# A change to a kernel

A Trainium2 kernel in raw Bass. Each change is traced through the code before it is run; then its result is given, and at the end why.

## The inputs

From the reference program:

~~~python
D_MODEL = 2048
BATCH = 1
SEQ = 256
DEPTH = 2
HEAD_DIM = 128
ATTN_WIDTH = D_MODEL // 2
N_HEADS_A = ATTN_WIDTH // HEAD_DIM
IDX_HEADS = 16
IDX_DIM = 64
INDEX_TOPK = 256
Q_BLOCK = 128
REL_BUCKETS = 32
REL_MAX_DIST = 128
CONV_CH = D_MODEL // 2
CONV_WIDTH = 31
POOL_WINDOWS = (2, 4, 8, 16)
POOL_GROUPS = len(POOL_WINDOWS)
POOL_CH = D_MODEL // POOL_GROUPS
N_GROUPS = 4
EXPERTS_PER_GROUP = 4
N_EXPERTS = N_GROUPS * EXPERTS_PER_GROUP
EXPERT_FF = D_MODEL // 4
INNER_TOPK = 2
IN_SPLITS = (ATTN_WIDTH, HEAD_DIM, HEAD_DIM, IDX_HEADS * IDX_DIM, IDX_DIM, IDX_HEADS, 2 * CONV_CH)
IN_WIDTH = sum(IN_SPLITS)
MIX_WIDTH = ATTN_WIDTH + CONV_CH
N_EVEN = (DEPTH + 1) // 2
N_ODD = DEPTH // 2
NORM_EPS = 1e-6
kernel_name = "dsa_conformer_pool_hmoe_hybrid"
_drawn_inputs = setup_inputs
def setup_inputs(seed: int = 0) -> dict:
    key = jax.random.key(seed)
    ks = jax.random.split(key, 24)
    def nrm(k, shape, scale):
        return jax.random.normal(k, shape, jnp.float32) * scale
    def gain(k, shape):
        return 1.0 + 0.05 * jax.random.normal(k, shape, jnp.float32)
    return {
        "x": nrm(ks[0], (BATCH, SEQ, D_MODEL), 1.0),
        "rel_bias": nrm(ks[1], (REL_BUCKETS, N_HEADS_A), 0.5),
        "mix_norm_e": gain(ks[2], (N_EVEN, D_MODEL)),
        "w_in_e": nrm(ks[3], (N_EVEN, D_MODEL, IN_WIDTH), D_MODEL ** -0.5),
        "q_norm_e": gain(ks[4], (N_EVEN, HEAD_DIM)),
        "k_norm_e": gain(ks[5], (N_EVEN, HEAD_DIM)),
        "conv_w_e": nrm(ks[6], (N_EVEN, CONV_WIDTH, CONV_CH), CONV_WIDTH ** -0.5),
        "conv_b_e": nrm(ks[7], (N_EVEN, CONV_CH), 0.02),
        "conv_ln_g_e": gain(ks[8], (N_EVEN, CONV_CH)),
        "conv_ln_b_e": nrm(ks[9], (N_EVEN, CONV_CH), 0.02),
        "w_out_e": nrm(ks[10], (N_EVEN, MIX_WIDTH, D_MODEL), MIX_WIDTH ** -0.5),
        "mix_norm_o": gain(ks[11], (N_ODD, D_MODEL)),
        "pool_w_o": nrm(ks[12], (N_ODD, POOL_GROUPS, POOL_CH, POOL_CH), POOL_CH ** -0.5),
        "pool_scale_o": gain(ks[13], (N_ODD, D_MODEL)),
        "ffn_norm": gain(ks[14], (DEPTH, D_MODEL)),
        "router_group_w": nrm(ks[15], (DEPTH, D_MODEL, N_GROUPS), D_MODEL ** -0.5),
        "router_group_b": nrm(ks[16], (DEPTH, N_GROUPS), 0.01),
        "router_expert_w": nrm(ks[17], (DEPTH, D_MODEL, N_EXPERTS), D_MODEL ** -0.5),
        "router_expert_b": nrm(ks[18], (DEPTH, N_EXPERTS), 0.01),
        "w_gate": nrm(ks[19], (DEPTH, N_EXPERTS, D_MODEL, EXPERT_FF), D_MODEL ** -0.5),
        "w_up": nrm(ks[20], (DEPTH, N_EXPERTS, D_MODEL, EXPERT_FF), D_MODEL ** -0.5),
        "w_down": nrm(ks[21], (DEPTH, N_EXPERTS, EXPERT_FF, D_MODEL), EXPERT_FF ** -0.5),
    }
def setup_inputs(seed=0):
    import zlib
    import numpy as np
    out = dict(_drawn_inputs(seed))
    spreads = {}
    factors = {'q_norm_e': 2.822,
     'k_norm_e': 2.755,
     'conv_ln_b_e': 3.107,
     'router_group_b': 3.613,
     'router_expert_b': 4.706}
    for name, (base, spread) in spreads.items():
        noise = np.random.default_rng([zlib.crc32(name.encode()), seed]).standard_normal(out[name].shape)
        drawn = base * np.exp(spread * noise) if base else spread * noise
        out[name] = __import__('jax').numpy.asarray(drawn.astype(out[name].dtype))
    for name, factor in factors.items():
        out[name] = (out[name] * factor).astype(out[name].dtype)
    return out
~~~

## The kernel

This version passes the check below. Parts that the changes do not touch are left out, as marked.

~~~python
from contextlib import ExitStack
import numpy as np
import concourse.bass as bass
from concourse import mybir
ALU = mybir.AluOpType
ACT = mybir.ActivationFunctionType
F32 = mybir.dt.float32
I32 = mybir.dt.int32
F32R = mybir.dt.float32r
X = mybir.AxisListType.X
P = 128
D = 2048
SEQ = 256
NT = SEQ // P
KC = D // P
HEADS, HD = 8, 128
# ... lines 17 to 20 left out
CC = CCH // P
PAD = TAPS - 1
WINDOWS = (2, 4, 8, 16)
NG, EPG = 4, 4
# ... lines 25 to 33 left out
IK0 = 2304
GA0 = 2384
# ... lines 36 to 42 stand in the diff
ROUND = NG * EPG * 12
PASS_BLOCKS = EPG * 12
# ... lines 45 to 50 left out
V_CB, V_LG, V_LB, V_QN, V_KN = 0, CC, 2 * CC, 3 * CC, 3 * CC + 1
# ... lines 52 to 65 left out
JOBS = mixer0_jobs()
JOB_AT = {name: i for i, (name, _) in enumerate(JOBS)}
BANKS = dict(JOBS)
# ... lines 69 to 73 left out
def owner_before(name, bank):
    before = [n for n, banks in JOBS[:JOB_AT[name]] if bank in banks]
# ... lines 76 to 81 left out
def build(nc, a):
    x_in, out = a["x"], a["out"]
    ctx = ExitStack()
    with ctx:
        def sb(name, shape, dt=F32):
            return ctx.enter_context(nc.sbuf_tensor(name, shape, dt))
        def sem(name):
            return ctx.enter_context(nc.semaphore(name))
        x_sb = sb("x_sb", [P, NT, D])
        xn = sb("xn", [P, NT * D])
        split_hi = sb("split_hi", [P, SPLITS, HALF], F32R)
        split_lo = sb("split_lo", [P, SPLITS, HALF], F32R)
        cat = sb("cat", [P, 4 * D], F32R)
        ring = sb("ring", [P, RING, BLK])
# ... lines 96 to 108 stand in the diff
        before = const_sb[:, P:2 * P]
        slot_no = const_sb[:, 2 * P:3 * P]
# ... lines 111 to 117 stand in the diff
            assert at + n <= WORK, (at, n)
            flat = work[:, at:at + n]
            if len(shape) == 2:
                flat = flat.rearrange("p (a b) -> p a b", b=shape[1])
# ... lines 122 to 127 stand in the diff
        conv, o = cut(o, CC, SEQ)
        iqT, o = cut(o, CC, SEQ)
        ikT, o = cut(o, SEQ)
        kT, o = cut(o, SEQ)
        v_sb, o = cut(o, NT, P)
        k_sb, o = cut(o, NT, P)
# ... lines 134 to 140 stand in the diff
        ksq, o = cut(o, 8)
        hsq, o = cut(o, NT, HEADS)
        hms, o = cut(o, NT, HEADS)
        hrs, o = cut(o, NT, HEADS)
# ... lines 145 to 152 stand in the diff
        mean_sb = il_relu[:, 0, 0:SEQ]
        rvar = top8[:, 0, 0:NT]
# ... lines 155 to 163 stand in the diff
            return [cat[:, at + i * a * b:at + (i + 1) * a * b].rearrange("p (a b) -> p a b", b=b) for i in range(2)]
        hT = cat_cut(0, KC, SEQ)
        convT = cat_cut(0, CC, SEQ)
        attnT = cat_cut(2 * D, HEADS, SEQ)
        dT = cat_cut(0, KC, SEQ)
# ... lines 169 to 181 stand in the diff
        pick, o3 = cut(o3, NT, P)
        comb_now, o3 = cut(o3, NT, EPG)
        comb_slot, o3 = cut(o3, EPG)
        lgt, o3 = cut(o3, NT, 20)
# ... lines 186 to 200 left out
        assert o3 <= GAIN_AT
        vec_rows = conv.rearrange("p a b -> p (a b)")[:, 0:3 * P].rearrange("p (a b) -> p a b", a=3)
        one_hot = conv.rearrange("p a b -> p (a b)")[0:BUCKETS, 512:1024]
        rel_sb = conv.rearrange("p a b -> p (a b)")[0:BUCKETS, 1024:1024 + HEADS]
        bias_row = conv.rearrange("p a b -> p (a b)")[0:HEADS, 1536:2048]
        npass_i = sb("npass_i", [P, 4], I32)
        ps = ctx.enter_context(nc.psum_tensor("ps", [P, 8, 512], F32))
        bias_dram = nc.dram_tensor("bias_dram", [HEADS, 512], F32, kind="Internal").ap()
        DVE_CHUNKS = ((0, 1), (4, 5))
        POOL_CHUNKS, SHARED_CHUNKS = (3, 2), (6, 7)
# ... lines 211 to 220 stand in the diff
        x_stored = sem("x_stored")
        down_started = sem("down_started")
# ... lines 223 to 229 left out
        xn_done = sem("xn_done")
        xT_done = sem("xT_done")
        xT_out = sem("xT_out")
# ... lines 233 to 266 left out
        mixer_in = [sem(f"mixer_in{s}") for s in range(RING)]
# ... lines 268 to 276 left out
        gain_in = sem("gain_in")
# ... lines 278 to 284 left out
        for l in range(2):
            moe.append({n: sem(f"{n}_{l}") for n in (
# ... lines 287 to 290 left out
            moe[l]["in"] = [sem(f"moe_in{l}_{s}") for s in range(RING)]
# ... lines 292 to 296 left out
        def kvi_block(kq):
            def parts(slot):
                out = []
                for h in range(2):
                    rows = slice(4 * kq + 2 * h, 4 * kq + 2 * h + 2)
                    mid, end = h * HALF + 2 * KVW, h * HALF + 2 * (KVW + IKW)
# ... lines 303 to 327 left out
        def unit_done(eng, l, p, e, kind):
            eng.wait_ge(moe[l]["used"], p * (2 * PASS_BLOCKS) + (8 * (UNITS.index((e, kind)) + 1) + SPLITS))
        def moe_slot(l, j):
            return (MOE0[l] + j) % RING
        def wait_for_job(eng, name):
            if name in STREAM_END:
                eng.wait_ge(mixer_used, STREAM_END[name])
            else:
                eng.wait_ge(job_done, job_number(name))
# ... lines 337 to 339 left out
        def emptied(name):
# ... lines 341 to 343 left out
            return {"a": (u_done, i + 1), "g": (th_done, i + 1), "flip": (bias_out, 1), "kvi": (k_scaled, 2), "iq": (iq_out, i + 1),
                    "kT": (kT_out, 1), "il": (relu_done, i + 1), "q": (qn_done, 2 * i + 2), "qT": (qT_out, i + 1),
# ... lines 346 to 351 stand in the diff
            for t in range(NT):
                sp.dma_start(x_sb[:, t, :], x_in[0, t * P:(t + 1) * P, :]).then_inc(x_loaded[t], 16)
            sp.dma_start(gain, a["mix_norm_e"].partition_broadcast(P)).then_inc(gain_in, 16)
            def small_loads():
                for dst, name in ((rel_sb, "rel_bias"), (one_hot, "one_hot")):
                    sp.dma_start(dst, a[name]).then_inc(rows_in, 16)
                row = lambda name, n: a[name][0].rearrange("(c p) -> c p", p=P)
                for at, src, n in ((V_CB, row("conv_b_e", CC), CC), (V_LG, row("conv_ln_g_e", CC), CC),
                                   (V_LB, row("conv_ln_b_e", CC), CC), (V_QN, a["q_norm_e"], 1),
                                   (V_KN, a["k_norm_e"], 1)):
                    sp.dma_start(vec_rows[at:at + n, 0, :], src).then_inc(rows_in, 16)
# ... lines 363 to 377 stand in the diff
                    small_loads()
                if b >= RING:
                    sp.wait_ge(mixer_lo, 2 * (b - RING + 1))
                for dst, src in parts(s):
                    sp.dma_start(dst, src).then_inc(mixer_in[s], 16)
            def load_moe(l, g, j):
                sp.dma_start(ring[:, moe_slot(l, j):moe_slot(l, j) + 1, :], moe_source(l, g, j)) \
                    .then_inc(moe[l]["in"][moe_slot(l, j)], 16)
            def stream_round(l, base):
                split = moe[l]["lo"]
                with sp.Fori(0, NG - 1) as g:
                    for j in range(RING, PASS_BLOCKS):
                        sp.wait_ge(split, g * (2 * PASS_BLOCKS) + 2 * (base + j - RING + 1))
                        if UNITS[j // 4] == (0, "d") and j % 4 == 0:
                            sp.sem_inc(down_started, 1)
                        load_moe(l, g, j)
                    for j in range(RING):
                        sp.wait_ge(split, g * (2 * PASS_BLOCKS) + 2 * (base + PASS_BLOCKS + j - RING + 1))
                        load_moe(l, g + 1, j)
                for j in range(RING, PASS_BLOCKS):
                    sp.wait_ge(split, 2 * ((NG - 1) * PASS_BLOCKS + base + j - RING + 1))
                    load_moe(l, NG - 1, j)
            for l in range(2):
                for j in range(RING):
                    owner = MOE0[l] + j - RING
                    if l == 0:
                        sp.wait_ge(mixer_lo, 2 * (owner + 1))
                    elif owner < POOL0:
                        sp.wait_ge(moe[0]["lo"], splits_more + 2 * (owner - MOE0[0] + 1))
                    else:
                        sp.wait_ge(pool_lo, 2 * (owner - POOL0 + 1))
                    load_moe(l, 0, j)
                stream_round(l, 0)
                sp.wait_ge(moe[l]["route_done"], 1)
                more = sp.value_load(npass_i[0:1, 2 * l + 1:2 * l + 2], min_val=0, max_val=NG)
                with sp.If(more > 0):
                    for j in range(RING):
                        sp.wait_ge(moe[l]["lo"], 2 * (ROUND + j - RING + 1))
                        load_moe(l, 0, j)
                    stream_round(l, ROUND)
                if l == 0:
                    splits_more = more * (2 * PASS_BLOCKS)
                    for g in range(NG):
                        sp.wait_ge(moe[0]["lo"], splits_more + 2 * (ROUND - RING + g + 1))
# ... lines 422 to 424 left out
                else:
                    for i in range(8):
                        t, b = i // 4, i % 4
                        sp.wait_ge(moe[1]["x_moved"], more * 8 + (8 * (NG - 1) + i + 2))
                        cols = slice(b * 512, (b + 1) * 512)
                        sp.dma_start(out[0, t * P:(t + 1) * P, cols], x_sb[:, t, cols]).then_inc(x_stored, 16)
            sp.wait_ge(x_stored, 16 * 8)
        @block.gpsimd
        def _(pool):
            def root(i):
                pool.wait_ge(sq_done, NT * (i + 1))
                nc.gpsimd.tensor_scalar(meansq[:, i], sumsq[:, i], 1.0 / D, EPS, ALU.mult, ALU.add) \
                    .then_inc(ms_done, 1)
                pool.wait_ge(ms_done, i + 1)
                nc.gpsimd.tensor_tensor(rstd[:, i], meansq[:, i], minus_half[:, 0:NT], ALU.pow) \
                    .then_inc(rstd_done, 1)
            def head_root(n, dst, tmp, src, width):
                nc.gpsimd.tensor_scalar(tmp, src, 1.0 / HD, EPS, ALU.mult, ALU.add).then_inc(head_ms, 1)
                pool.wait_ge(head_ms, n + 1)
                nc.gpsimd.tensor_tensor(dst, tmp, minus_half[:, 0:width], ALU.pow).then_inc(head_rs, 1)
# ... lines 445 to 447 left out
            def step(ins):
                ins.then_inc(pool_step, 1)
# ... lines 450 to 456 stand in the diff
                for w in range(first, last):
                    if w + 1 < last:
                        if w > first:
                            pool.wait_ge(pool_step, steps[0])
# ... lines 461 to 467 stand in the diff
            pool.wait_ge(vec_out, 1)
            for i in range(2):
                convolve(POOL_CHUNKS[0], 16 * i, (16, TAPS)[i])
                for t in range(NT):
                    pool.wait_ge(hsq_done, NT * i + t + 1)
                    heads = slice(4 * i, 4 * i + 4)
                    head_root(1 + NT * i + t, hrs[:, t, heads], hms[:, t, heads], hsq[:, t, heads], 4)
            convolve(POOL_CHUNKS[1], 0, TAPS)
            for n in range(SHARED_TAPS):
# ... lines 477 to 480 left out
                before = conv[:, c, :] if w else vec_sb[:, V_CB + c:V_CB + c + 1].to_broadcast([P, SEQ])
                step(nc.gpsimd.tensor_tensor(conv[:, c, :], products[n % 4], before, ALU.add))
            pool.wait_ge(ln_step, 4)
            nc.gpsimd.tensor_tensor(rstd_conv, rvar, minus_half[:, 0:NT], ALU.pow).then_inc(ln_pool, 1)
            def add_passes(l):
# ... lines 486 to 488 left out
                with pool.Fori(1, n) as p:
                    for i in range(8):
                        t, b = i // 4, i % 4
                        pool.wait_ge(m["staged"], (p - 1) * 8 + (i + 1))
                        cols = x_sb[:, t, b * 512:(b + 1) * 512]
                        nc.gpsimd.tensor_tensor(cols, stage[:, i % STAGES, :], cols, ALU.add).then_inc(m["x_moved"], 1)
# ... lines 495 to 500 left out
        def _(act):
# ... lines 502 to 511 left out
            def load_gain(i, row):
                act.wait_ge(xn_done, NT * i)
                act.dma_start(gain, row.partition_broadcast(P)).then_inc(gain_in, 16)
# ... lines 515 to 518 left out
            def split_to(end):
                for u in range(at[0], end):
                    b, n = u // 2, 2 * (KVW + IKW) if u // 2 in kvi_at else HALF
                    if u % 2 == 0:
                        act.wait_ge(mixer_in[b % RING], mixer_landed(b))
                    if u >= SPLITS:
                        act.wait_ge(mixer_used, u - SPLITS + 1)
                    copy(split_hi[:, u % SPLITS, 0:n], raw_half(b % RING, u % 2, n)).then_inc(mixer_hi, 1)
                at[0] = end
            def split_past(name, more):
                split_to(STREAM_END[name] + more)
# ... lines 530 to 541 left out
            copy(bias_row, ps[0:HEADS, 3, :]).then_inc(vec_out, 1)
# ... lines 543 to 555 left out
            act.dma_start(bias_up, bass.AP(tensor=bias_dram.tensor, offset=0,
                                           ap=[[1, P], [512, HEADS], [1, SEQ]])).then_inc(bias_loaded, 16)
# ... lines 558 to 570 left out
            copy(bias_sb.rearrange("p h s -> p (h s)"), ps[:, 2:6, :].rearrange("p b n -> p (b n)")).then_inc(bias_out, 1)
            split_past("iq1", 1)
            iq_copy(1)
            for i in range(12):
# ... lines 575 to 578 left out
                nc.scalar.activation(il_relu[:, i % 2, :], ps[:, BANKS[f"il{i}"][0], :], ACT.Relu).then_inc(relu_done, 1)
# ... lines 580 to 594 left out
            for i in range(4):
# ... lines 596 to 598 left out
                wait_job(f"qT{i}")
# ... lines 600 to 615 left out
            for i in range(6):
# ... lines 617 to 619 left out
                dst = pT0[:, i * 512:(i + 1) * 512] if i < 2 else pT1[:, (i - 2) // 2, (i % 2) * 512:(i % 2) * 512 + 512]
                copy(dst, ps[:, BANKS[f"pT{i}"][0], :]).then_inc(pT_out, 1)
# ... lines 622 to 631 left out
            for n in range(SHARED_TAPS):
                c, w = SHARED_CHUNKS[n % 2], n // 2
                if n >= len(products):
                    act.wait_ge(pool_step, POOL_STEPS + n - len(products) + 1)
                copy(products[n % 4], uT[:, c, w:w + SEQ], cw_sb[:, w * CC + c:w * CC + c + 1]).then_inc(tap_made, 1)
# ... lines 637 to 639 left out
            for h in range(2):
                act.wait_ge(ln_step, 2 + h)
                half = slice(4 * h, 4 * h + 4)
                nc.scalar.activation(vsq[:, half, :], conv[:, half, :], ACT.Square).then_inc(squared, 1)
            split_past("wa3", 4)
            def hi_of_conv(j):
                act.wait_ge(conv_done, j + 1)
                copy(convT[0][:, 2 * j:2 * j + 2, :], conv[:, 2 * j:2 * j + 2, :]).then_inc(conv_hi, 1)
            for j in range(4):
                act.wait_ge(ln_step, 5 + j)
                for c in (2 * j, 2 * j + 1):
                    last = nc.scalar.activation(conv[:, c, :], conv[:, c, :], ACT.Identity,
# ... lines 652 to 654 left out
                nc.scalar.activation(th_conv[:, 2 * j:2 * j + 2, :], conv[:, 2 * j:2 * j + 2, :], ACT.Tanh) \
# ... lines 656 to 659 left out
            load_gain(1, a["ffn_norm"][0:1, :])
            split_to(STREAM_END["wc3"])
# ... lines 662 to 667 stand in the diff
                    copy(hT32[:, 4 * kq:4 * kq + 4, t * P:(t + 1) * P], ps[:, q, :].rearrange("p (k s) -> p k s", k=4)) \
                        .then_inc(xT_out, 1)
                def split(p, first, last):
                    for u in range(first, last):
                        if u % 2 == 0:
                            act.wait_ge(m["in"][moe_slot(l, u // 2)],
                                        p * (16 * PASS_BLOCKS // RING) + 16 * (u // 2 // RING + 1))
# ... lines 675 to 679 left out
                act.wait_ge(m["exp_in"], 2)
                nc.scalar.activation(ex_e, el, ACT.Exp).then_inc(m["exp_out"], 1)
# ... lines 682 to 689 stand in the diff
                        .then_inc(m["slots_hi"], 1)
                for q in range(4):
# ... lines 692 to 695 left out
                def one_pass(p, first_pass=False):
# ... lines 697 to 706 left out
                    for u in range(4, 19):
                        split(p, u, u + 1)
                        if not first_pass and u - 3 in SCATTER_AT:
# ... lines 710 to 713 left out
                            if i >= STAGES:
                                act.wait_ge(m["x_moved"], (p - 1) * 8 + (i - STAGES + 2))
                            copy(stage[:, i % STAGES, :], ps[:, BANK_Y + i % 4, :]).then_inc(m["staged"], 1)
# ... lines 717 to 740 left out
                    one_pass(p)
                unit_done(act, l, more + (NG - 1), EPG - 1, "d")
# ... lines 743 to 754 stand in the diff
                    act.wait_ge(mix_done, 2 * (u // 2 - 1))
                copy(split_hi[:, u % SPLITS, :], raw_half((POOL0 + u // 2) % RING, u % 2)).then_inc(pool_hi, 1)
            moe_act(1)
        @block.vector
        def _(dve):
            tt = nc.vector.tensor_tensor
            ts = nc.vector.tensor_scalar
            stt = nc.vector.scalar_tensor_tensor
            nc.vector.memset(minus_half[:], -0.5)
# ... lines 764 to 768 left out
            def norm(i, permuted):
                if i:
                    dve.wait_ge(x_ready, i)
                else:
# ... lines 773 to 785 stand in the diff
                    stt(out=dst, in0=src, scalar=rstd[:, i, t:t + 1], in1=by, op0=ALU.mult, op1=ALU.mult).then_inc(xn_done, 1)
            def low(dst, full, hi):
                return tt(dst, full, hi.bitcast(F32), ALU.subtract)
            def split_channels():
                for q in range(8):
                    t, kq = q // 4, q % 4
                    at = (slice(None), slice(4 * kq, 4 * kq + 4), slice(t * P, (t + 1) * P))
                    dve.wait_ge(normed_hi, q + 1)
                    low(hT[1][at], ps[:, q, :].rearrange("p (k s) -> p k s", k=4), hT[0][at]).then_inc(xT_out, 1)
            def turned_channels(n):
                for q in range(1, 8, 2):
                    t, kq = q // 4, q % 4
                    dve.wait_ge(xT_done, 8 * n + q + 1)
                    nc.vector.tensor_copy(hT32[:, 4 * kq:4 * kq + 4, t * P:(t + 1) * P],
# ... lines 800 to 805 left out
            def convolve(first, last):
                for n in range(first, last):
# ... lines 808 to 812 left out
                    else:
                        dve.wait_ge(conv_step, n - 1)
                        stt(out=conv[:, c, :], in0=uT[:, c, w:w + SEQ], scalar=tap, in1=conv[:, c, :],
                            op0=ALU.mult, op1=ALU.add).then_inc(conv_step, 1)
# ... lines 817 to 828 left out
            def split_past(name, more, taps=0):
                split_to(STREAM_END[name] + more, taps)
            def gated_input(i):
# ... lines 832 to 834 left out
                stt(out=uT[:, 4 * i:4 * i + 4, PAD:PAD + SEQ], in0=th_glu, scalar=1.0,
                    in1=ps[:, first:first + 2, :].rearrange("p b (c s) -> p (b c) s", s=SEQ),
                    op0=ALU.add, op1=ALU.mult).then_inc(u_done, 1)
                dve.wait_ge(u_done, i + 1)
            def normalise_q(i):
                for t in range(NT):
                    dve.wait_ge(qsq_done, NT * i + t + 1)
                    nc.vector.tensor_reduce(hsq[:, t, 4 * i:4 * i + 4],
                                            qn[:, t, 512 * i:512 * i + 512].rearrange("p (h d) -> p h d", h=4),
                                            X, ALU.add).then_inc(hsq_done, 1)
# ... lines 845 to 853 left out
            for t in range(NT):
                ts(k_sb[:, t, :], ps[:, t, 0:P], ksq[:, 4 + t:5 + t], None, ALU.mult).then_inc(k_scaled, 1)
# ... lines 856 to 875 left out
            for r in range(TOPK // 8):
# ... lines 877 to 879 left out
                for t in range(NT):
                    S = (t + 1) * P
                    src = picked if r else score
                    if r:
                        dve.wait_ge(topk_step, n - 2)
                    nc.vector.max(top8[:, t, :], src[:, t, 0:S]).then_inc(topk_step, 1)
                    n += 1
                    dve.wait_ge(topk_step, n)
                    nc.vector.match_replace(picked[:, t, 0:S], top8[:, t, :], src[:, t, 0:S], TAKEN).then_inc(topk_step, 1)
# ... lines 889 to 895 left out
            for t in range(NT):
                S = (t + 1) * P
                stt(out=picked[:, t, 0:S], in0=picked[:, t, 0:S], scalar=NEG, in1=causal[:, SEQ - S:SEQ],
                    op0=ALU.add, op1=ALU.add).then_inc(topk_step, 1)
            split_past("q0", 1)
            dve.wait_ge(topk_step, n + 4)
            for t, (dst, src) in enumerate(((logits0, bias_sb[:, :, P:SEQ]), (bias_sb, bias_sb))):
                S = (t + 1) * P
                tt(dst, src, picked[:, t, 0:S].unsqueeze(1).to_broadcast([P, HEADS, S]), ALU.add).then_inc(logit_step, 1)
# ... lines 905 to 913 left out
            for t, (flat, lg) in enumerate(((flat0, logits0), (flat1, bias_sb))):
                wait_job(f"lg{t}")
                first, end = BANKS[f"lg{t}"][0], BANKS[f"lg{t}"][-1] + 1
                src = ps[:, first:end, :].rearrange("p b n -> p (b n)")
                stt(out=flat, in0=src, scalar=HD ** -0.5, in1=flat, op0=ALU.mult, op1=ALU.add).then_inc(logit_step, 1)
# ... lines 919 to 938 left out
            def add_x(n, t, bank):
                cols = x_sb[:, t, n * 512:(n + 1) * 512]
                tt(cols, ps[:, bank, :], cols, ALU.add).then_inc(x_added, 1)
# ... lines 942 to 945 left out
            for n in range(3):
                split_past(f"wa{n}", 2, 4)
                add_job(f"wa{n}")
            split_past("wa3", 0, 4)
            convolve(at[1], DVE_TAPS)
            wait_job("mean")
            ts(mean_sb, ps[:, BANKS["mean"][0], 0:SEQ], 1.0 / CCH, None, ALU.mult).then_inc(ln_step, 1)
            dve.wait_ge(ln_step, 1)
# ... lines 954 to 967 stand in the diff
                two = conv[:, 2 * j:2 * j + 2, :]
                tt(two, two, ps[:, BANKS["rstd"][0], 0:SEQ].unsqueeze(1).to_broadcast([P, 2, SEQ]), ALU.mult).then_inc(ln_step, 1)
            def silu(j):
                dve.wait_ge(th_conv_done, j + 1)
                two = conv[:, 2 * j:2 * j + 2, :]
                stt(out=two, in0=th_conv[:, 2 * j:2 * j + 2, :], scalar=1.0, in1=two, op0=ALU.add, op1=ALU.mult) \
                    .then_inc(conv_done, 1)
            def lo_of_conv(j):
                dve.wait_ge(conv_hi, j + 1)
                two = slice(2 * j, 2 * j + 2)
                low(convT[1][:, two, :], conv[:, two, :], convT[0][:, two, :]).then_inc(conv_lo, 1)
# ... lines 979 to 990 left out
            for n in range(4):
                split_past(f"wc{n}", min(2, 4 * (3 - n)))
                if n == 0:
                    dve.wait_ge(x_added, 8)
# ... lines 995 to 1004 stand in the diff
                        dve.wait_ge(m["hi"], p * (2 * PASS_BLOCKS) + (u + 1))
                        low(split_lo[:, u % SPLITS, :], raw_half(moe_slot(l, u // 2), u % 2), split_hi[:, u % SPLITS, :]) \
# ... lines 1007 to 1009 left out
                def chain(ins):
                    steps[0] += 1
                    ins.then_inc(m["route_step"], 1)
                    dve.wait_ge(m["route_step"], steps[0])
                def first_max(dst, src, val):
                    chain(nc.vector.tensor_reduce(val, src, X, ALU.max))
                    chain(tt(t4a, src, val.to_broadcast([P, NT, 4]), ALU.is_equal))
                    chain(tt(t4a, t4a, prio.unsqueeze(1).to_broadcast([P, NT, 4]), ALU.mult))
                    chain(nc.vector.tensor_reduce(gmax, t4a, X, ALU.max))
# ... lines 1019 to 1026 stand in the diff
                tick_off().then_inc(m["exp_in"], 1)
                dve.wait_ge(m["exp_out"], 1)
                chain(nc.vector.tensor_reduce(col(1), ex_g, X, ALU.add))
                chain(nc.vector.reciprocal(col(2), col(1)))
# ... lines 1031 to 1033 left out
                chain(tt(p4, lgt[:, :, NG:20].rearrange("p t (g e) -> p t g e", g=NG),
                         oneh.unsqueeze(3).to_broadcast([P, NT, NG, EPG]), ALU.mult))
                chain(nc.vector.tensor_reduce(el, prod.rearrange("p t (g e) -> p t e g", g=NG), X, ALU.add))
                first_max(sel1, el, col(3))
                chain(stt(out=t4b, in0=sel1, scalar=NEG, in1=el, op0=ALU.mult, op1=ALU.add))
# ... lines 1039 to 1077 left out
                def y_lo(p, b):
                    dve.wait_ge(m["y_hi"], p * 4 + (b + 1))
                    cols = slice(b * 512, (b + 1) * 512)
                    low(y[1][:, cols], ps[:, BANK_Y + b, :], y[0][:, cols]).then_inc(m["y_lo"], 1)
                def add_y(p, i):
                    t, b = i // 4, i % 4
                    dve.wait_ge(m["scattered"], p * 8 + (i + 1))
                    cols = x_sb[:, t, b * 512:(b + 1) * 512]
                    tt(cols, ps[:, BANK_Y + b, :], cols, ALU.add).then_inc(m["x_moved"], 1)
# ... lines 1087 to 1089 left out
                def one_pass(p, first_pass=False):
                    def gate(e):
                        dve.wait_ge(m["th_gate_done"], p * EPG + (e + 1))
                        stt(out=gated[:, e % 2, :], in0=th_gate[:, e % 2, :], scalar=1.0, in1=ps[:, e % 2, :],
                            op0=ALU.add, op1=ALU.mult).then_inc(m["gated_done"], 1)
# ... lines 1095 to 1145 left out
                    add_y(more + (NG - 1), i)
                dve.wait_ge(m["x_moved"], n * 8 + 1)
# ... lines 1148 to 1154 stand in the diff
                    .then_inc(pool_lo, 1)
            for u in range(SPLITS):
# ... lines 1157 to 1161 left out
            for i in range(8):
# ... lines 1163 to 1168 left out
                tt(mixed[:, i % 2, :], ps[:, i, :], scale_bc[:, g * 512:(g + 1) * 512], ALU.mult).then_inc(mix_step, 1)
                dve.wait_ge(mix_step, 2 * i + 1)
                cols = x_sb[:, t, g * 512:(g + 1) * 512]
                tt(cols, mixed[:, i % 2, :], cols, ALU.add).then_inc(mix_step, 1)
# ... lines 1173 to 1176 left out
        def _(pe):
            mm = nc.tensor.matmul
# ... lines 1179 to 1182 left out
            def turn_vectors():
# ... lines 1184 to 1188 left out
                mm(ps[0:HEADS, 3, :], rel_sb, one_hot, start=True, stop=True).then_inc(vec_done, 1)
            def turn_x(i, n):
                for q in range(8):
                    t, kq = q // 4, q % 4
                    if kq == 0:
                        pe.wait_ge(xn_done, NT * i + t + 1)
# ... lines 1195 to 1219 left out
            def channels_job(name, between=lambda q: None):
                start_job(name)
                for q in range(8):
                    between(q)
                    w = next_unit(2, 512)
                    for k in range(2):
                        first, end = q == 0 and k == 0, q == 7 and k == 1
# ... lines 1227 to 1241 left out
            def kvi_job():
                start_job("kvi")
                for q in range(8):
# ... lines 1245 to 1248 left out
                    for k in range(2):
                        first, end = q == 0 and k == 0, q == 7 and k == 1
# ... lines 1251 to 1387 left out
            out_job("wa3", attnT, beside_wa3)
            pe.wait_ge(conv_step, DVE_TAPS)
            pe.wait_ge(pool_step, POOL_STEPS + SHARED_TAPS)
            channel_sum("mean", conv, 1)
# ... lines 1392 to 1396 left out
            for t in range(NT):
                last = mm(ps[:, BANKS["rstd"][0], t * P:(t + 1) * P], ones[:], rstd_diag[:, t, :], start=True, stop=True)
            last.then_inc(job_done, 1)
# ... lines 1400 to 1413 stand in the diff
                mm(ps[:, BANK_T, 0:NG], before, oneh[:, 0, :], start=True, stop=True)
                mm(ps[:, BANK_T, 8:8 + NG], ones[:], oneh[:, 0, :], start=True, stop=False)
                mm(ps[:, BANK_T, 8:8 + NG], before, oneh[:, 1, :], start=False, stop=True)
                mm(ps[:, BANK_T, 16:16 + NG], ones[:], oneh[:, 0, :], start=True, stop=False)
                mm(ps[:, BANK_T, 16:16 + NG], ones[:], oneh[:, 1, :], start=False, stop=True).then_inc(m["rank_done"], 1)
                def gather(p, quads=range(4)):
                    pe.wait_ge(m["pick_ready"], p + 1)
                    for q in quads:
                        if q >= 2:
                            pe.wait_ge(m["gather_out"], p * 4 + (q - 1))
                        for k in range(4 * q, 4 * q + 4):
                            for t in range(NT):
                                last = mm(ps[:, GATHER_BANK[q], (k % 4) * P:(k % 4 + 1) * P],
# ... lines 1427 to 1502 left out
                    one_pass(p)
                for i in range(8):
# ... lines 1505 to 1511 stand in the diff
                   start=True, stop=False)
                last = mm(ps[:, bank, off + P:off + SEQ], xn[:, D + c * P:D + (c + 1) * P],
                          band[:, 1, g * SEQ + P:(g + 1) * SEQ], start=False, stop=True)
# ... lines 1515 to 1528 left out
def shape_constants():
    i = np.arange(P)
    before = (i[:, None] < i[None, :]).astype(np.float32)
# ... lines 1532 to 1543 left out
    band = np.zeros((SEQ, NG, SEQ), np.float32)
# ... lines 1545 to 1547 left out
    band = band.reshape(NT, P, NG * SEQ).transpose(1, 0, 2)
# ... lines 1549 to 1561 left out
~~~

## The check

Each version is built for the chip and then run in the instruction-level simulator with its race detector on. The run must end, and the outputs must be finite and agree with the reference within bounds. A version can fail by a data race, a semaphore race, a deadlock, NaN or inf, wrong values, a read of memory that it has not written, or a refusal by the build. The simulator fills memory that was never written with NaN and refuses most reads of bytes that still belong to an earlier tile.

## Change 1, to the kernel above

~~~diff
--- before.py
+++ after.py
@@ -36,7 +36,7 @@
 GG0 = 3408
 KVW = 256
 IKW = 80
-RING = 6
+RING = 8
 BLK = 4 * 512
 HALF = BLK // 2
 SPLITS = 4
@@ -96,13 +96,13 @@
         const_sb = sb("const_sb", [P, 4 * P + SEQ + 8])
         vec_sb = sb("vec_sb", [P, V_ROWS])
         cw_sb = sb("cw_sb", [P, CW_ROWS])
-        router_w = sb("router_w", [P, 2, KC, 20])
-        router_b = sb("router_b", [P, 2, 20])
+        router_w = sb("router_w", [P, KC, 20])
+        router_b = sb("router_b", [P, 20])
         ones = sb("ones", [P, P])
         sumsq = sb("sumsq", [P, 4, NT])
         meansq = sb("meansq", [P, 4, NT])
         rstd = sb("rstd", [P, 4, NT])
-        minus_half = sb("minus_half", [P, SEQ])
+        minus_half = sb("minus_half", [P, 8])
         tick = sb("tick", [P, 24])
         upside = const_sb[:, 3 * P + SEQ + 8:]
         ident = const_sb[:, 0:P]
@@ -111,7 +111,7 @@
         causal = const_sb[:, 3 * P:3 * P + SEQ]
         prio = const_sb[:, 3 * P + SEQ:3 * P + SEQ + 4]
         pickT = sb("pickT", [P, NT, P], F32R)
-        WORK = 13448
+        WORK = 9968
         work = sb("work", [P, WORK])
         def cut(at, *shape):
             n = int(np.prod(shape))
@@ -122,6 +122,7 @@
             if len(shape) == 3:
                 flat = flat.rearrange("p (a b c) -> p a b c", b=shape[1], c=shape[2])
             return flat, at + n
+        STAGES = 3
         GAIN_AT = CC * (PAD + SEQ) + CC * SEQ
         gain, _ = cut(GAIN_AT, D)
         uT, o = cut(0, CC, PAD + SEQ)
@@ -134,7 +135,8 @@
         ik2, o = cut(o, NT, P)
         iw_sb, o = cut(o, NT, IH)
         il_relu, o = cut(o, 2, 512)
-        tap_out, o = cut(o, 2, SEQ)
+        tap_out = k_sb.rearrange("p t d -> p (t d)").rearrange("p (i s) -> p i s", s=SEQ)
+        tap_out2 = ik2.rearrange("p t d -> p (t d)")
         score, o = cut(o, NT, SEQ)
         picked, o = cut(o, NT, SEQ)
         top8, o = cut(o, NT, 8)
@@ -145,8 +147,8 @@
         smax, o = cut(o, NT, HEADS)
         ssum, o = cut(o, NT, HEADS)
         srec, o = cut(o, NT, HEADS)
-        bias_sb, o = cut(o, HEADS, SEQ)
-        logits0, o = cut(o, HEADS, P)
+        bias_sb = xn[:, NT * HEADS * HD:].rearrange("p (h s) -> p h s", h=HEADS)
+        logits0 = il_relu.rearrange("p a b -> p (a b)").rearrange("p (h s) -> p h s", h=HEADS)
         bias_up = uT.rearrange("p a b -> p (a b)")[:, 0:HEADS * SEQ].rearrange("p (h s) -> p h s", h=HEADS)
         th_glu = logits0.rearrange("p h s -> p (h s)").rearrange("p (c s) -> p c s", s=SEQ)
         th_conv = uT.rearrange("p a b -> p (a b)")[:, 0:CC * SEQ].rearrange("p (h s) -> p h s", h=CC)
@@ -155,9 +157,9 @@
         rstd_conv = top8[:, 0, NT:2 * NT]
         rstd_diag = il_relu[:, 1, 0:SEQ].rearrange("p (t s) -> p t s", t=NT)
         vsq = iqT
-        products = [tap_out[:, 0, :], tap_out[:, 1, :], il_relu[:, 0, SEQ:], il_relu[:, 1, SEQ:]]
+        products = [tap_out[:, 0, :], tap_out2, il_relu[:, 0, SEQ:], il_relu[:, 1, SEQ:]]
         qn = xn[:, 0:NT * HEADS * HD].rearrange("p (t c) -> p t c", t=NT)
-        qT = xn[:, NT * HEADS * HD:].rearrange("p (h s) -> p h s", h=HEADS)
+        qT = iqT
         pT0 = qn.rearrange("p t c -> p (t c)")[:, 0:HEADS * P]
         pT1 = iqT.rearrange("p a b -> p (a b)").rearrange("p (s c) -> p s c", s=2)
         def cat_cut(at, a, b):
@@ -169,13 +171,12 @@
         hgT = cat_cut(0, KC, P)
         actT = cat_cut(2 * D, FC, P)
         y = [cat[:, (2 + i) * D:(3 + i) * D] for i in range(2)]
-        scale_bc, o2 = cut(8020, D)
-        band, o2 = cut(o2, NT, 4 * SEQ)
+        scale_bc = gain
+        next_gain, o2 = cut(0, D)
         mixed, o2 = cut(o2, 2, 512)
-        hT32, _ = cut(8020, KC, SEQ)
-        STAGES = 3
+        band, _ = cut(GAIN_AT + D + STAGES * 512, NT, 4 * SEQ)
+        hT32, _ = cut(0, KC, SEQ)
         stage, end = cut(GAIN_AT + D, STAGES, 512)
-        assert end <= 8020
         th_gate, o3 = cut(0, 2, 512)
         gated, o3 = cut(o3, 2, 512)
         act, o3 = cut(o3, 512)
@@ -211,10 +212,12 @@
         DVE_TAPS = 4 * TAPS
         POOL_STEPS = 2 * TAPS * len(POOL_CHUNKS)
         SHARED_TAPS = TAPS * len(SHARED_CHUNKS)
-        const_in = sem("const_in")
+        router_in = sem("router_in")
         rows_in = sem("rows_in")
         x_loaded = [sem(f"x_loaded{t}") for t in range(NT)]
         scale_in = sem("scale_in")
+        band_in = sem("band_in")
+        next_gain_in = sem("next_gain_in")
         bias_stored = sem("bias_stored")
         bias_loaded = sem("bias_loaded")
         bias_out = sem("bias_out")
@@ -346,6 +349,12 @@
                     "lg": (logit_step, 3 + 3 * i), "mean": (ln_step, 1), "var": (ln_step, 4), "rstd": (ln_step, 8),
                     "wa": (x_added, 2 * i + 2), "wc": (x_added, 2 * i + 10), "pT": (pT_out, i + 1),
                     "oT": (attn_lo, i + 1)}[kind]
+        def load_router(eng, l):
+            for cols, name in ((slice(0, NG), "group"), (slice(NG, 20), "expert")):
+                eng.dma_start(router_w[:, :, cols], a[f"router_{name}_w"][l].rearrange("(p k) g -> p k g", k=KC)) \
+                    .then_inc(router_in, 16)
+                eng.dma_start(router_b[:, cols], a[f"router_{name}_b"][l:l + 1, :].partition_broadcast(P)) \
+                    .then_inc(router_in, 16)
         block = ctx.enter_context(nc.Block())
         @block.sync
         def _(sp):
@@ -363,15 +372,7 @@
                 taps = a["conv_w_e"][0].rearrange("w (c p) -> (w c) p", p=P)
                 for h in range(2):
                     sp.dma_start(vec_rows[0:CW_HALF, 1 + h, :], taps[h * CW_HALF:(h + 1) * CW_HALF, :]).then_inc(rows_in, 16)
-                for l in range(2):
-                    sp.dma_start(router_w[:, l, :, 0:NG], a["router_group_w"][l].rearrange("(p k) g -> p k g", k=KC)) \
-                        .then_inc(const_in, 16)
-                    sp.dma_start(router_w[:, l, :, NG:20], a["router_expert_w"][l].rearrange("(p k) g -> p k g", k=KC)) \
-                        .then_inc(const_in, 16)
-                    sp.dma_start(router_b[:, l, 0:NG], a["router_group_b"][l:l + 1, :].partition_broadcast(P)) \
-                        .then_inc(const_in, 16)
-                    sp.dma_start(router_b[:, l, NG:20], a["router_expert_b"][l:l + 1, :].partition_broadcast(P)) \
-                        .then_inc(const_in, 16)
+                load_router(sp, 0)
             for b, parts in enumerate(mixer_blocks):
                 s = b % RING
                 if b == RING:
@@ -450,7 +451,7 @@
                 steps[0] += 1
             def convolve(c, first, last):
                 times = lambda w: step(nc.gpsimd.tensor_tensor(
-                    tap_out[:, w % 2, :], uT[:, c, w:w + SEQ],
+                    (tap_out[:, 0, :], tap_out2)[w % 2], uT[:, c, w:w + SEQ],
                     cw_sb[:, w * CC + c:w * CC + c + 1].to_broadcast([P, SEQ]), ALU.mult))
                 pool.wait_ge(u_done, c // 4 + 1)
                 times(first)
@@ -461,7 +462,7 @@
                         times(w + 1)
                     pool.wait_ge(pool_step, steps[0] - (w + 1 < last))
                     before = conv[:, c, :] if w else vec_sb[:, V_CB + c:V_CB + c + 1].to_broadcast([P, SEQ])
-                    step(nc.gpsimd.tensor_tensor(conv[:, c, :], tap_out[:, w % 2, :], before, ALU.add))
+                    step(nc.gpsimd.tensor_tensor(conv[:, c, :], (tap_out[:, 0, :], tap_out2)[w % 2], before, ALU.add))
                 pool.wait_ge(pool_step, steps[0])
             pool.wait_ge(kvi_out, 2)
             head_root(0, ksq[:, 4:6], ksq[:, 2:4], ksq[:, 0:2], 2)
@@ -662,6 +663,8 @@
             def moe_act(l):
                 m = moe[l]
                 norm(1 if l == 0 else 3)
+                if l == 1:
+                    act.wait_ge(xn_done, NT * 4)
                 for q in range(0, 8, 2):
                     t, kq = q // 4, q % 4
                     act.wait_ge(xT_done, 8 * (1 + l) + q + 1)
@@ -682,8 +685,8 @@
                 act.wait_ge(m["route_done"], 1)
                 if l == 0:
                     load_gain(2, a["mix_norm_o"])
-                    act.dma_start(scale_bc, a["pool_scale_o"][0:1, :].partition_broadcast(P)).then_inc(scale_in, 16)
-                    act.dma_start(band, a["band"]).then_inc(scale_in, 16)
+                    act.dma_start(band, a["band"]).then_inc(band_in, 16)
+                    load_router(act, 1)
                 def slots_hi(p, q):
                     act.wait_ge(m["gathered"], p * 4 + (q + 1))
                     copy(hgT[0][:, 4 * q:4 * q + 4, :], ps[:, GATHER_BANK[q], :].rearrange("p (k s) -> p k s", k=4)) \
@@ -743,12 +746,14 @@
                 y_hi()
             moe_act(0)
             norm(2)
+            act.dma_start(next_gain, a["ffn_norm"][1:2, :].partition_broadcast(P)).then_inc(next_gain_in, 16)
+            act.wait_ge(xn_done, NT * 3)
+            act.dma_start(scale_bc, a["pool_scale_o"][0:1, :].partition_broadcast(P)).then_inc(scale_in, 16)
             for u in range(2 * NG):
                 if u == SPLITS:
                     for i in range(8):
                         act.wait_ge(dT_done, i + 1)
                         copy(dT[0][:, 2 * i:2 * i + 2, :], ps[:, i, :].rearrange("p (c s) -> p c s", c=2)).then_inc(pooled_hi, 1)
-                    load_gain(3, a["ffn_norm"][1:2, :])
                 if u % 2 == 0:
                     act.wait_ge(pool_in[u // 2], 16)
                 if u >= SPLITS:
@@ -773,13 +778,16 @@
                     dve.wait_ge(x_loaded[0], 16)
                 stt(out=xn[:, 0:D], in0=x_sb[:, 0, :], scalar=1.0, in1=x_sb[:, 0, :], op0=ALU.mult, op1=ALU.mult,
                     accum_out=sumsq[:, i, 0:1]).then_inc(sq_done, 1)
-                dve.wait_ge(gain_in, 16 * (i + 1))
+                if i == 3:
+                    dve.wait_ge(next_gain_in, 16)
+                else:
+                    dve.wait_ge(gain_in, 16 * (i + 1))
                 dve.wait_ge(rstd_done, i + 1)
                 dve.wait_ge(sq_done, NT * (i + 1))
                 if i == 0:
                     dve.wait_ge(x_loaded[1], 16)
                 for t in range(NT):
-                    dst, src, by = xn[:, t * D:(t + 1) * D], x_sb[:, t, :], gain
+                    dst, src, by = xn[:, t * D:(t + 1) * D], x_sb[:, t, :], next_gain if i == 3 else gain
                     if permuted:
                         dst = dst.rearrange("p (k j) -> p k j", k=KC)
                         src, by = [z.rearrange("p (j k) -> p k j", k=KC) for z in (src, by)]
@@ -954,14 +962,13 @@
             for h in range(2):
                 half = conv[:, 4 * h:4 * h + 4, :]
                 tt(half, half, mean_sb.unsqueeze(1).to_broadcast([P, 4, SEQ]), ALU.subtract).then_inc(ln_step, 1)
-            split_past("wa3", 3)
+            split_past("wa3", 4)
             wait_job("var")
             ts(rvar, ps[:, BANKS["var"][0], 0:NT], 1.0 / CCH, EPS, ALU.mult, ALU.add).then_inc(ln_step, 1)
             dve.wait_ge(ln_pool, 1)
             for t in range(NT):
                 ts(rstd_diag[:, t, :], ident, rstd_conv[:, t:t + 1], None, ALU.mult).then_inc(diag_done, 1)
             add_job("wa3")
-            split_past("wa3", 4)
             def scale_conv(j):
                 if j == 0:
                     wait_job("rstd")
@@ -995,10 +1002,11 @@
                 add_job(f"wc{n}")
             dve.wait_ge(x_added, 16)
             tick_off().then_inc(x_ready, 1)
-            dve.wait_ge(const_in, 16 * 8)
             def moe_dve(l):
                 m = moe[l]
                 norm(1 if l == 0 else 3, True)
+                if l == 1:
+                    dve.wait_ge(xn_done, NT * 4)
                 turned_channels(1 + l)
                 def split(p, first, last):
                     for u in range(first, last):
@@ -1019,8 +1027,9 @@
                     chain(tt(dst, t4a, gmax.to_broadcast([P, NT, 4]), ALU.is_equal))
                 col = lambda i: stat[:, i, :].unsqueeze(2)
                 dve.wait_ge(m["router_done"], 1)
+                dve.wait_ge(router_in, 16 * 4 * (l + 1))
                 src = ps[:, 2, 0:64].rearrange("p (t c) -> p t c", t=NT)[:, :, 0:20]
-                chain(tt(lgt, src, router_b[:, l, :].unsqueeze(1).to_broadcast([P, NT, 20]), ALU.add))
+                chain(tt(lgt, src, router_b[:].unsqueeze(1).to_broadcast([P, NT, 20]), ALU.add))
                 glog = lgt[:, :, 0:NG]
                 chain(nc.vector.tensor_reduce(col(0), glog, X, ALU.max))
                 chain(tt(oneh, glog, col(0).to_broadcast([P, NT, NG]), ALU.subtract))
@@ -1148,7 +1157,7 @@
                 tick_off().then_inc(x_ready, 1)
             moe_dve(0)
             norm(2, False)
-            dve.wait_ge(scale_in, 32)
+            dve.wait_ge(scale_in, 16)
             def pool_split(u):
                 dve.wait_ge(pool_hi, u + 1)
                 low(split_lo[:, u % SPLITS, :], raw_half((POOL0 + u // 2) % RING, u % 2), split_hi[:, u % SPLITS, :]) \
@@ -1400,14 +1409,14 @@
             out_job("wc0", convT, lambda q: pe.wait_ge(conv_lo, q + 1))
             for n in range(1, 4):
                 out_job(f"wc{n}", convT)
-            pe.wait_ge(const_in, 16 * 8)
             def moe_pe(l):
                 m = moe[l]
                 pe.sem_inc(m["used"], SPLITS)
                 turn_x(1 if l == 0 else 3, 1 + l)
+                pe.wait_ge(router_in, 16 * 4 * (l + 1))
                 for t in range(NT):
                     for k in range(KC):
-                        last = mm(ps[:, 2, 32 * t:32 * t + 20], hT32[:, k, t * P:(t + 1) * P], router_w[:, l, k, :],
+                        last = mm(ps[:, 2, 32 * t:32 * t + 20], hT32[:, k, t * P:(t + 1) * P], router_w[:, k, :],
                                   start=(k == 0), stop=(k == KC - 1))
                 last.then_inc(m["router_done"], 1)
                 pe.wait_ge(m["rank_in"], 1)
@@ -1505,7 +1514,7 @@
                     scatter(more + (NG - 1), i, True)
             moe_pe(0)
             pe.wait_ge(xn_done, NT * 3)
-            pe.wait_ge(scale_in, 32)
+            pe.wait_ge(band_in, 16)
             for c in range(KC):
                 bank, off, g = c // 2, (c % 2) * SEQ, c // 4
                 mm(ps[:, bank, off:off + SEQ], xn[:, c * P:(c + 1) * P], band[:, 0, g * SEQ:(g + 1) * SEQ],
~~~

### Trace

1. The diff, in order:
- `RING` goes from 6 to 8, which changes ring slots, `mixer_in`, `moe["in"]` and the prefetch distances.
- `router_w` and `router_b` hold one layer; `minus_half` is 8 wide; `WORK` is 9968.
- `tap_out` moves to `k_sb` and `tap_out2` to `ik2`. `bias_sb` moves to the upper half of `xn`, `logits0` and `th_glu` to `il_relu`, and `qT` to `iqT`.
- `scale_bc` becomes `gain`. `next_gain`, `mixed`, `band` and `hT32` get new offsets.
- `router_in`, `band_in` and `next_gain_in` are new; `load_router` runs on SP and later on ACT.
- Pool alternates between the two tap buffers.
- ACT and DVE wait for `xn_done` 8 before layer 1's transposes are copied. ACT moves its gain and scale DMAs.
- The DVE split of `wa3` plus 4 moves earlier; PE and DVE take the new router and band waits.

2. Space. The ring grows 2*2048*4 = 16384 bytes. Savings are 3480*4 = 13920, 1280 + 80 for the router, and 992 for `minus_half`: 16272. Net growth is 112 bytes. The total is `x_sb`, `xn` and the two splits 65536, `cat` 32768, ring 65536, constants 3104, vectors about 104, taps about 992, router 1360, `ones` 512, statistics, `tick` and `minus_half` about 224, `pickT` 1024, `work` 39872, `npass_i` 16. That is about 211048. The Trainium skill's SBUF page leaves about 208 KiB, 212992 bytes, usable. It fits with about 1.9 KB left.

3. Offsets in `work`. `uT` is 0..2288 and `conv` 2288..4336. `iqT` is 4336..6384, `ikT` to 6640, `kT` to 6896, `v_sb` to 7152, `k_sb` to 7408, `ik2` to 7664, `iw_sb` to about 7696, and `il_relu` to about 8720. Removing 512 + 2048 + 1024 from the old extent of at most 13448 leaves at most 9864. `stage` is 6384..7920 and `band` is 7920..9968, which equals `WORK`. `hT32` is 0..4096, below `gain` at 4336. The `cut` assertions hold.

4. Ring arithmetic. `PASS_BLOCKS` is 48, and 48 % 8 = 0, so slots repeat per pass. A slot receives 6 loads per pass, and `16 * 48 // 8` = 96. Block 0 waits for 16, block 8 for 32, and block 47 for 96. SP at j = 8 waits for `lo` >= 2; in the next group's prefetch j = 0 it waits for 2*(48-8+1) = 82, so block 40 has been split. Both match the slot's owner. Could `down_started` be skipped? A unit beginning at block 8 is included by `range(8, 48)`; the order in `UNITS` is left out, but (0, "d") following gate and up starts no earlier than that.

5. Pool blocks and layer 1. Pool loads wait for owners `ROUND - 8 + g`. With NG = 4 and `MOE0[1]` = `POOL0 + 4`, layer 1's j = 0..3 own `POOL0-4 .. POOL0-1` and take the `moe[0]["lo"]` wait; j = 4..7 take `pool_lo` 2, 4, 6, 8. Correct, given the evident block numbering.

6. Does Pool overwrite `k_sb` before `kT` reads it? Pool's printed waits are `kvi_out`, `vec_out` 1 and `u_done` 1. No direct wait for `kT` appears. `u_done` follows a write of `uT`, while `bias_up` shares `uT` and must have been consumed by the flip. ACT issues `bias_out`, then immediately `split_past("iq1", 1)`, so the a/g stream comes after iq1. With kT ahead of the indexer and of these a/g jobs on PE, `u_done` implies kT has read `k_sb`; the TensorE page states that MATMULs complete in program order. The exact job list is left out, but the printed order supports this. `ik2` rests on the same chain.

7. `th_glu` in `il_relu`: can tanh overwrite an indexer result still being read? The ACT wait before tanh and the last score reader are left out, so this remains a risk but not a finding. Later uses are clearer: `logits0` is first written after top-k. `products` and `mean_sb` follow the pT copies, whose PE jobs have read both logits buffers.

8. `qT = iqT`. ACT writes after `wait_job("qT…")`; PE finished the indexer reads of `iqT` before those jobs. `pT1` overwrites it only after the pT2 job, later on PE than both lg jobs. `vsq` is later still. `bias_sb` in `xn[:,2048:]` is written after the flip, when the first transposes have read `xn`; `qn` and `pT0` use only the lower 2048. Norm 1 rewrites `xn` after attention. No live overlap is printed.

9. `hT32` at 0, layer 0. `th_conv` and `conv` are finished before `x_added` 16 and `x_ready`. Router outputs such as `lgt` share the range but are written after `router_done`, when PE has read all of `hT32`. Layer 1: `next_gain` occupies 0..2048 and is read by norm 3. Both copying engines wait for `xn_done` 8, four norms with NT = 2, so this overlap is closed. `mixed` at 2048..3072 is consumed on DVE before then.

10. Gains. Load 2 waits for `xn_done` 4, and norm 2 waits for `gain_in` 48. ACT starts `next_gain` after its own norm 2; `x_ready` 2 has covered the expert gate buffers, though ACT's norm body is left out. It waits for `xn_done` 6 before putting `pool_scale_o` into `gain`. DVE waits for `scale_in` 16. Norm 3 waits for `next_gain_in` 16. No fourth `gain_in` count is needed.

11. Band and router. The band DMA is issued after `route_done`, over dead attention scratch and beyond `stage`. PE waits for `band_in` 16. Router DMAs add 64 per layer, matching 64 and 128. Layer 1's load follows `route_done` 0, after PE read the weights and DVE read the bias. The layer 0 waits are already passed, so the increments cannot satisfy them wrongly. The destinations have 4 and 16 columns as before.

12. The moved split. ACT's split of four units follows the squares, which need only `ln_step` 2 and 3. DVE has issued both before its split. The fourth unit needs all wa3 units used; PE finishes wa3 before the second half of mean, `channel_sum("mean", conv, 1)`, independent of `add_job("wa3")`. No cycle results. Printed uses of `minus_half` need at most 4 columns.

13. Forecast: no printed fault stands. The riskiest new access is tanh through `th_glu` over `il_relu`, whose deciding lines are absent. Of the printed overlaps, the riskiest is `hT32` over `next_gain`, closed by `wait_ge(xn_done, NT * 4)` on both ACT and DVE. A pass is expected, with a data race as the main alternative.

Verdict before the run: it passes the check (chance of passing: 70 in 100).

### Result

The version passed the check.

## Why change 1 passed

A near version failed with a data race:

~~~text
RaceCondition: Single-core race (core 0)
WRITE(work) without proper synchronization with prior op READ(work) which is DVE instruction #957, but this WRITE is only synchronized with DVE instructions through #956.
Prior Instruction I-6512 : DVE TensorScalarPtr out=[dt.float32@xn_set+2048:[[4096, 128], [1, 2048]]] in=[dt.float32@x_sb_set+2048:[[4096, 128], [1, 16], [16, 128]], dt.float32@rstd_set+7:[[8, 128], [1, 1]], dt.float32@work_set:[[9968, 128], [1, 16], [16, 128]]] op0=AluOpType.mult reverse0=False op1=AluOpType.mult reverse1=False apply_transpose=False is_tensor_scalar_addr=False is_scalar_tensor_tensor=True is_tensor_tensor_scan=False negate_second_output=False  update:S[xn_done]++1
[cut]
~~~

From that version to this one:

~~~diff
--- before.py
+++ after.py
@@ -1006,4 +1006,6 @@
                 m = moe[l]
                 norm(1 if l == 0 else 3, True)
+                if l == 1:
+                    dve.wait_ge(xn_done, NT * 4)
                 turned_channels(1 + l)
                 def split(p, first, last):
~~~

The easiest place to break is the new overlap at the start of `work`. `next_gain` is `cut(0, D)`, elements 0 to 2047, and `hT32` is `cut(0, KC, SEQ)`, elements 0 to 4095. Norm 3 reads `next_gain` in two `stt` instructions on DVE, one per `t`, and each raises `xn_done`, to 7 and then 8.

The first copy in `turned_channels` is q = 1, with t = 0. It waits only for `xT_done`. PE's matching wait is `pe.wait_ge(xn_done, NT * i + t + 1)`, which is 7 for i = 3, t = 0, so the t = 1 `stt` is not covered. That copy writes inside elements 1024 to 2047.

The near version lacked `dve.wait_ge(xn_done, NT * 4)`. Its message fits: the prior read I-6512 has output `xn_set+2048` and scalar `rstd_set+7`, so i = 3, t = 1, and it reads `work_set` from 0. The write is synchronized through #956 but not #957. The printed part of the message does not name the writer; it is likely that first DVE copy, since the repair adds a wait on DVE alone. The wait for 8 orders it. ACT's copies have their own `act.wait_ge(xn_done, NT * 4)`.

That the checker does not take DVE's program order as ordering a write after a read is inferred: the message calls the write unsynchronized with DVE #957, and a wait on DVE alone removed the fault.

On a chip. No chip run of this version is shown, and a pass in the simulator leaves that open.

The trace in hindsight. The forecast was right. Step 9 decided it: it put `next_gain` at 0..2048 under `hT32` and closed the overlap with `xn_done` 8 on both engines. It did not spell out why `xT_done` is insufficient, and step 13 ranked the unseen `th_glu` order above this access. Steps 4, 5, 6, 7, 8 and 10 lean partly on lines left out: the order of `UNITS`, the values of `MOE0`, the job order on PE, the wait before the tanh, and ACT's norm body. The pass settles for the checker that the `th_glu`, `k_sb` and `ik2` reuse is ordered and that the kernel fits, which agrees with the total of 211048 bytes against about 208 KiB.

To carry over. When a buffer is laid over an operand of a two-part DVE loop, check that the overwriting instruction waits for the last part's read; a wait that passes through a consumer of the first part covers only the first.
